# A change to a kernel

A Trainium2 kernel in Tile. Each change is traced through the code before it is run; then its result is given, and at the end why.

## The inputs

From the reference program:

~~~python
D_MODEL = 1024
BATCH = 1
SEQ = 128
DEPTH = 1
DEC_BATCH = 1
DEC_SEQ = 1024
PAST_LEN = 128
GRID_W = 64
D_RNN = 1024
N_LRU_HEADS = 4
LRU_HEAD_DIM = D_RNN // N_LRU_HEADS
LRU_C = 8.0
CONV_W = 4
CONV_LEFT = 2
CONV_RIGHT = 1
D_FNET = 512
N_FNET_GROUPS = 8
FNET_GROUP_DIM = D_FNET // N_FNET_GROUPS
N_IN = 2 * D_RNN + D_FNET + 2 * D_MODEL
D_FF = ((8 * D_MODEL + 3 * 256 - 1) // (3 * 256)) * 256
EPS = 1e-6
kernel_name = "hybrid_rglru_fnet_diffusion_step"
_drawn_inputs = setup_inputs
def setup_inputs(seed: int = 0) -> dict:
    key = jax.random.key(seed)
    ks = jax.random.split(key, 26)
    f32 = jnp.float32
    nrm = lambda k, s, sc: jax.random.normal(k, s, f32) * sc
    u = jax.random.uniform(ks[15], (DEPTH, 2, D_RNN), f32, minval=0.9, maxval=0.999)
    a0 = u ** (1.0 / LRU_C)
    lru_lambda = jnp.log(a0) - jnp.log1p(-a0)
    return {
        "x_prompt": nrm(ks[0], (BATCH, SEQ, D_MODEL), 1.0),
        "x_sample": nrm(ks[1], (DEC_BATCH, DEC_SEQ, D_MODEL), 1.0),
        "state_lru": nrm(ks[2], (DEC_BATCH, DEPTH, 2, D_RNN), 0.5),
        "c": nrm(ks[3], (DEC_BATCH, D_MODEL), 1.0),
        "c_ctx": nrm(ks[4], (D_MODEL,), 1.0),
        "norm1_g": 1.0 + nrm(ks[5], (DEPTH, D_MODEL), 0.02),
        "norm2_g": 1.0 + nrm(ks[6], (DEPTH, D_MODEL), 0.02),
        "ada_w": nrm(ks[7], (DEPTH, D_MODEL, 6 * D_MODEL), 0.02),
        "ada_b": nrm(ks[8], (DEPTH, 6 * D_MODEL), 0.02),
        "w_in": nrm(ks[9], (DEPTH, D_MODEL, N_IN), D_MODEL ** -0.5),
        "b_in": nrm(ks[10], (DEPTH, N_IN), 0.02),
        "conv_w": nrm(ks[11], (DEPTH, CONV_W, D_RNN), CONV_W ** -0.5),
        "conv_b": nrm(ks[12], (DEPTH, D_RNN), 0.02),
        "lru_wa": nrm(ks[13], (DEPTH, 2, N_LRU_HEADS, LRU_HEAD_DIM, LRU_HEAD_DIM), LRU_HEAD_DIM ** -0.5),
        "lru_ba": nrm(ks[14], (DEPTH, 2, D_RNN), 0.02),
        "lru_wx": nrm(ks[16], (DEPTH, 2, N_LRU_HEADS, LRU_HEAD_DIM, LRU_HEAD_DIM), LRU_HEAD_DIM ** -0.5),
        "lru_bx": nrm(ks[17], (DEPTH, 2, D_RNN), 0.02),
        "lru_lambda": lru_lambda,
        "w_lru_out": nrm(ks[18], (DEPTH, D_RNN, D_MODEL), D_RNN ** -0.5),
        "w_fnet_out": nrm(ks[19], (DEPTH, D_FNET, D_MODEL), D_FNET ** -0.5),
        "w_out": nrm(ks[20], (DEPTH, D_MODEL, D_MODEL), D_MODEL ** -0.5),
        "ffn_w_in": nrm(ks[21], (DEPTH, D_MODEL, 2 * D_FF), D_MODEL ** -0.5),
        "ffn_w_out": nrm(ks[22], (DEPTH, D_FF, D_MODEL), D_FF ** -0.5),
        "final_g": 1.0 + nrm(ks[23], (D_MODEL,), 0.02),
    }
def setup_inputs(seed=0):
    import zlib
    import numpy as np
    out = dict(_drawn_inputs(seed))
    spreads = {}
    factors = {'norm1_g': 4.608, 'norm2_g': 7.801, 'lru_ba': 8.0, 'lru_bx': 7.469, 'final_g': 2.907}
    for name, (base, spread) in spreads.items():
        noise = np.random.default_rng([zlib.crc32(name.encode()), seed]).standard_normal(out[name].shape)
        drawn = base * np.exp(spread * noise) if base else spread * noise
        out[name] = __import__('jax').numpy.asarray(drawn.astype(out[name].dtype))
    for name, factor in factors.items():
        out[name] = (out[name] * factor).astype(out[name].dtype)
    return out
~~~

## The kernel

This version passes the check below. Parts that the changes do not touch are left out, as marked.

~~~python
import math
import sys
from contextlib import ExitStack
import numpy as np
import concourse.bass as bass
import concourse.tile as tile
from concourse import mybir
from concourse._compat import with_exitstack
F32 = mybir.dt.float32
F32R = mybir.dt.float32r
AF = mybir.ActivationFunctionType
ALU = mybir.AluOpType
PSUM = bass.MemoryType.PSUM
DRAM = bass.MemoryType.DRAM
P = 128
D = 1024
KD = D // P
LAT = 1024
CTX = 128
T = LAT + CTX
CH = T // 3
H = T // 2
# ... lines 23 to 30 stand in the diff
EPS = 1e-6
NT = 33
MARGIN = 2.0
_VECS = [("n1g", 8), ("n2g", 8), ("fg", 8), ("b_in", 36), ("cw", 32), ("cb", 8), ("ba", 16), ("bx", 16),
         ("lam", 16), ("st", 16), ("ada_b", 48), ("c", 16)]
VOFF, NV = {}, 0
# ... lines 37 to 40 left out
    return ap.rearrange("p (c n) -> p c n", c=3)
class Step:
    def __init__(self, t, pe, post=None, pieces=(), pre=None, before=None, quiet=False):
        self.t, self.pe, self.post, self.pieces, self.pre, self.before = t, pe, post, list(pieces), pre, before
        self.quiet, self.after = quiet, None
# ... lines 46 to 52 stand in the diff
    lp = ctx.enter_context(tc.tile_pool(name="lp", bufs=4))
    tp = ctx.enter_context(tc.tile_pool(name="tp", bufs=NT))
    sm = ctx.enter_context(tc.tile_pool(name="sm", bufs=2))
    psa = ctx.enter_context(tc.tile_pool(name="psa", bufs=2, space=PSUM))
    dr = ctx.enter_context(tc.tile_pool(name="dr", bufs=1, space=DRAM))
    pools, open_pools = {}, {}
    def open_pool(key, *defs, **kw):
        for g in reversed(open_pools.pop(key, [])):
            g.__exit__(None, None, None)
        gs = [tc.tile_pool(name=n, bufs=b, reuse_waits="tile", **kw) for n, b in defs]
        for (n, _), g in zip(defs, gs):
            pools[n.rstrip("0123456789")] = g.__enter__()
        open_pools[key] = gs
    def close_pools():
        for key in list(open_pools):
            open_pool(key)
    scope = {"w": 0}
    def scope_w(n):
        scope["w"] = n
        open_pool("w", *([("wraw%d" % n, 4), ("who%d" % n, 5)] if n == 1 else [("wraw%d" % n, 3), ("whl%d" % n, 3)]))
# ... lines 73 to 75 left out
    held = []
# ... lines 77 to 79 left out
    def TT(name, dt=F32, shape=(P, T)):
        t = tp.tile(list(shape), dt, name=name, tag="T")
        held.append(t)
        return t
    def LL(name, shape=(P, T)):
        return lp.tile(list(shape), F32, name=name, tag="L")
    def Z(name="z"):
        return pools["psz"].tile([P, 3, 512], F32, name=name, tag="z")
    def G(name="g"):
        return pools["psg"].tile([P, 2, 512], F32, name=name, tag="g")
    def A(name="a"):
        return psa.tile([P, 512], F32, name=name, tag="a")
# ... lines 92 to 94 left out
    sgb_d = dr.tile([KD, P, T], F32, name="sgb_d")
    gbob_d = dr.tile([KD, P, T], F32, name="gbob_d")
# ... lines 97 to 116 left out
    def V(name, i=0, n=1):
# ... lines 118 to 140 left out
    pieces, scopes = [], []
    state = {"dma": 0, "prep": 0}
    raws, hls = {}, {}
    class Item:
        def __init__(self, dma, prep, scope):
            self.dma, self.prep, self.scope = dma, prep, scope
    def raw_tile():
        return pools["wraw"].tile([P, 1024], F32, name="wr", tag="wr")
    def piece_dma(i):
        src = pieces[i]
# ... lines 151 to 156 left out
    cost = {"A": 0.0, "D": 0.0}
    def piece_prep(i):
        if isinstance(pieces[i], Item):
            hls[i] = pieces[i].prep()
            return
        r = raws.pop(i)
        h = pools["whl"].tile([P, 2, 1024], F32R, name="hl", tag="hl")
        nc_a.copy(h[:, 0], r)
        nc_v.tensor_sub(h[:, 1], r, h[:, 0].bitcast(F32))
        hls[i] = h
        cost["A"] += 1.1
        cost["D"] += 1.25
    def advance(dma_to, prep_to):
        end = next((i for i in range(state["prep"], len(pieces)) if scopes[i] != scope["w"]), len(pieces))
        prep_to = min(prep_to, end)
        dma_to = min(dma_to, end)
        while state["prep"] < prep_to:
            if state["dma"] <= state["prep"]:
                piece_dma(state["dma"])
                state["dma"] += 1
            piece_prep(state["prep"])
            state["prep"] += 1
# ... lines 179 to 186 stand in the diff
            for i, (w, xx) in enumerate(passes):
                for c in range(3):
                    nc_t.matmul(ps[:, c, :CH], w, xx[:, c * CH:(c + 1) * CH],
                                start=(k == first and i == 0), stop=(k == last and i == 2))
    def split(src, hi, lo, eng=None):
        (eng or nc_v.tensor_copy)(hi, src)
        nc_v.tensor_sub(lo, src, hi.bitcast(F32))
    def token_tiles(lo, hi):
        out = []
        for a in range(lo, hi, P):
            n = min(P, hi - a)
            out.append((a + n - P, P - n, a, n))
        return out
    def stat_mean(acc, *spans):
        st = A("st")
        for t, (a, _, _, _) in enumerate(q for s in spans for q in token_tiles(*s)):
            nc_t.matmul(st[:, 2 * t:2 * t + 2], acc[:, a:a + P], omean[:], start=True, stop=True)
# ... lines 204 to 212 left out
    def stat_bcast(rr, dst, skip=None):
# ... lines 214 to 226 left out
        nc_v.tensor_tensor(na, nl, lam, op=ALU.min)
# ... lines 228 to 230 left out
        nc_v.tensor_scalar(e2, ey, 2.0, None, op0=ALU.add)
# ... lines 232 to 244 left out
        nc_v.tensor_scalar(pm, nl, 0.0, None, op0=ALU.max)
        nc_v.scalar_tensor_tensor(spp, ser, 2.0, pm, op0=ALU.mult, op1=ALU.add)
        nc_v.tensor_scalar(spn, spp, -8.0, None, op0=ALU.mult)
        nc_v.tensor_scalar(spp, spp, 8.0, None, op0=ALU.mult)
    hhi, hlo = [None] * KD, [None] * KD
    def ada_split(q):
        hl = []
# ... lines 252 to 261 left out
        ps = A("adaps")
# ... lines 263 to 304 left out
    bg = []
    def drain(n=0):
        while len(bg) > n:
            bg.pop(0)[0]()
    def zpost_sigmoid_spill(dst, bi):
        def post(ps, m):
            s = TT("sg")
            nc_a.activation(v3(s[:]), ps[:, :, :CH], AF.Sigmoid, bias=V("b_in", bi + m))
            nc_p.dma_start(dst[m], s[:])
            cost["A"] += 1.3
        return post
    def zstep(piece, post, m, hi=None, lo=None, free=False):
        box = {}
        def pe(hl):
            ps = Z()
            box["ps"] = ps
            mm3(ps, hl[0], lambda k: k, range(KD), hi or hhi, lo or hlo, 0, KD - 1)
            if free:
                (hi or hhi).clear()
                (lo or hlo).clear()
# ... lines 325 to 366 left out
    def xr_post(ps, b):
# ... lines 368 to 370 left out
        bias = V("b_in", b)
# ... lines 372 to 375 left out
        cw = [V("cw", 8 * k + b) for k in range(4)]
# ... lines 377 to 389 left out
    def gate_steps(b):
        box = {}
        steps = []
        hd = b // 2
        for g in range(4):
            def pe(hl, g=g):
                ps = Z()
                box["ps"] = ps
                if g == 0:
                    box["hl"] = hl[0]
                mm3(ps, box["hl"], lambda k, g=g: 2 * g + k - 2 * hd, (2 * hd, 2 * hd + 1), xchi, xclo,
                    2 * hd, 2 * hd + 1)
            def post(g=g):
                t = TT(f"g{b}_{g}")
                d = g // 2
                nc_a.activation(v3(t[:]), box["ps"][:, :, :CH], AF.Sigmoid,
                                bias=V("ba" if g % 2 == 0 else "bx", 8 * d + b))
                box["g", g] = t
                cost["A"] += 1.3
                if g == 3:
                    bg.extend(lru_tasks(b, box))
                    if b % 2 == 1:
                        for q in (b - 1, b):
                            del xchi[q], xclo[q]
            steps.append(Step(2.95, pe, post, [gatew[b // 2, b % 2]] if g == 0 else [], quiet=g < 3))
        return steps
    def lru_tasks(b, box):
# ... lines 417 to 437 left out
        def f_scan(d):
# ... lines 439 to 444 left out
            else:
# ... lines 446 to 451 left out
                nc_v.tensor_copy(stt[:, 8 + b:9 + b], sq[d][:, LAT:LAT + 1])
        def f_rec():
            nc_v.tensor_add(sq[0], sq[0], sq[1])
        def f_p():
            nc_v.tensor_mul(sq[0], sq[0], e["gel"])
            nc_p.dma_start(p_d[b], sq[0][:])
            del xc[b]
            for q in (a, sq, r, gi):
                q.clear()
            box.clear()
            e.clear()
        seq = [(f_load, 0, 0)]
        for f, ca, cd in ((f_exp, 1.35, 0), (f_tanh, 1.35, 0), (f_ix, 0, 1.35), (f_sq, 0, 0.7), (f_m2, 0, 1.35),
                          (f_sqrt, 1.3, 0), (f_scan, 0, 3.1)):
            for d in range(2):
                seq.append(((lambda f=f, d=d: f(d)), ca, cd))
        seq.append((f_rec, 0, 1.35))
        seq.append((f_p, 0, 1.35))
        return seq
# ... lines 471 to 489 stand in the diff
                    rh = hl_k[:, 0, (k % 4) * 256:(k % 4) * 256 + 256]
                    rl = hl_k[:, 1, (k % 4) * 256:(k % 4) * 256 + 256]
                    th, tl = hhi[k][:, t * P:(t + 1) * P], hlo[k][:, t * P:(t + 1) * P]
                    nc_t.matmul(ps, th, rh, start=(k == 0), stop=False)
                    nc_t.matmul(ps, th, rl, start=False, stop=False)
                    nc_t.matmul(ps, tl, rh, start=False, stop=(k == KD - 1))
# ... lines 496 to 502 stand in the diff
                nc_v.tensor_add(xs[t // 4][:, t % 4:t % 4 + n, :], z, bias.to_broadcast([P, n, 256]))
            cost["D"] += 3.5
# ... lines 505 to 633 stand in the diff
            t = LL("pl")
            nc_s.dma_start(t[:], p_d[k])
            lbox["p", k] = t
        def g(k):
            if k + 1 < KD:
# ... lines 639 to 646 stand in the diff
        q = lbox.pop(("gbob", m))
        nc_v.tensor_mul(v3(s[:]), ps[:, :, :CH], v3(s[:]))
        nc_v.tensor_add(s, s, q)
        for h in range(2):
            sc = s[:, h * H:(h + 1) * H]
            t = mx[h][m] = TT("mx", F32R, (P, 2, H))
            nc_a.copy(t[:, 0], sc)
            nc_v.tensor_sub(t[:, 1], sc, t[:, 0].bitcast(F32))
        cost["D"] += 4.2
        cost["A"] += 1.4
    x2 = [None] * KD
    acc2 = {}
    def resid(dst, ps, gq, m, src, lo, hi):
        e = min(hi, LAT)
        nc_v.scalar_tensor_tensor(dst[:, lo:e], ps[:, :e - lo], mods[:, gq, 0, m:m + 1], src[:, lo:e],
                                  op0=ALU.mult, op1=ALU.add)
        if e < hi:
            nc_v.scalar_tensor_tensor(dst[:, e:hi], ps[:, e - lo:hi - lo], mods[:, gq, 1, m:m + 1], src[:, e:hi],
                                      op0=ALU.mult, op1=ALU.add)
# ... lines 666 to 669 left out
    def accum_sq(m, lo, hi, add, new=None):
# ... lines 671 to 679 left out
    def mm_half(ps, w, ks, xs, first=True, last=True):
# ... lines 681 to 688 left out
    def wo_step(m, half):
        box = {}
        lo = half * H
        def pe(hl):
            if half == 0:
                w = hl[0]
                if m >= 5:
                    lbox["wo", m] = w
            else:
                w = lbox.pop(("wo", m)) if m >= 5 else hl[0]
            ps = box["ps"] = G()
            mm_half(ps, lambda e, k: w[:, e, k * P:(k + 1) * P], range(KD), lambda k: (mx[half][k][:, 0], mx[half][k][:, 1]))
            if m == (4 if half else KD - 1):
                mx[half][:] = [None] * KD
                if half:
                    scope_w(1)
        def post():
            src = lbox.pop(("x", m, half))
# ... lines 707 to 721 left out
        def pre():
# ... lines 723 to 732 left out
    def norm2_bcast(half):
# ... lines 734 to 739 left out
        dst, skip = [], []
# ... lines 741 to 754 left out
        def f(k):
            norm2_scale(k, 0)
            t = bop[k] = TT("b1", F32R, (P, 2, H))
            o = x2[k][:, :H]
            nc_a.activation(t[:, 0], o, AF.Identity, bias=mods[:, 1, 0, k:k + 1])
            nc_v.scalar_tensor_tensor(t[:, 1], o, mods[:, 1, 0, k:k + 1], t[:, 0].bitcast(F32), op0=ALU.add,
                                      op1=ALU.subtract)
            norm2_shift(k, 0)
        return [((lambda k=k: f(k)), 1.6, 1.6) for k in (1, 5, 2, 6, 3, 7, 0, 4)]
    def norm2_tasks1():
        def f(q):
            for k in (q, q + 4):
                norm2_scale(k, 1)
                norm2_shift(k, 1)
            b12, b2 = x2[q][:, H:], x2[q + 4][:, H:]
            t = b22[q] = TT("b22", F32R, (P, 2, H))
            nc_a.copy(t[:, 0], b2)
            nc_v.tensor_sub(x2[q][:, :H], b12, x2[q][:, :H])
            nc_v.tensor_sub(b12, b2, b12)
            nc_v.tensor_sub(t[:, 1], b2, t[:, 0].bitcast(F32))
        def g(q):
            b2 = x2[q + 4][:, H:]
            nc_v.tensor_sub(b2, b2, x2[q][:, :H])
            nc_v.tensor_sub(x2[q + 4][:, :H], x2[q + 4][:, :H], b2)
            for k in (q, q + 4):
                thi[k] = TT("thi", F32R, (P, 2, H))
                tlo[k] = TT("tlo", F32R, (P, 2, H))
                split(two(x2[k][:]), thi[k], tlo[k][:], nc_a.copy)
                x2[k] = None
# ... lines 784 to 788 left out
        def f(k):
            if name == "B11":
                return bop[k][:, 0], bop[k][:, 1]
            if name == "B21":
                return bop[k + 4][:, 0], bop[k + 4][:, 1]
            if name == "B22":
                return b22[k][:, 0], b22[k][:, 1]
            q, c = {"T1": (k, 0), "T3": (k, 1), "T4": (k + 4, 0), "T2": (k + 4, 1)}[name]
            return thi[q][:, c], tlo[q][:, c]
# ... lines 798 to 803 left out
    def unit_items(j, rest):
# ... lines 805 to 812 left out
        def parts(src):
# ... lines 814 to 843 left out
        tail = [Item(no, lambda: parts(un.x[:, 512:]), 1), Item(no, lambda: parts(un.x[:, 0:512]), 1),
                Item(no, lambda: parts(un.a2[:, 512:]), 1), Item(no, s4_, 1)]
        return s2 + tail if rest else head + s2 + a12 + tail
    def unit_steps(j, rest=None, W=None):
# ... lines 848 to 851 left out
            def pe(hl):
                if first:
                    setattr(un, grp, G())
                w = hl[0]
                mm_half(getattr(un, grp), lambda e, k: w[:, e, k * P:(k + 1) * P], range(4), x_of(x), first)
# ... lines 857 to 868 left out
            nc_v.tensor_add(two(un.w1[:, 0:H]), ps("be"), two(un.w1[:, 0:H]))
# ... lines 870 to 897 left out
        for n, item in zip(order, items):
            grp, x, first, post = todo[n]
# ... lines 900 to 913 left out
    def fo_step(gi, m):
# ... lines 915 to 917 left out
        box = {}
        def pe(hl):
            ps = Z()
            box["ps"] = ps
            if m % per == 0:
                fbox["w"] = hl[0]
            mm3(ps, fbox["w"], lambda j: (m % per) * n + j - js[0], js, shi, slo, js[0], js[-1])
        def post():
            resid2(x2[m], box["ps"], 3, m, x2[m])
            resid(x2[m], box["ps"][:, 2, :], 3, m, x2[m], 768, T)
            cost["D"] += 1.6
            nxt = GRPS[gi + 1]
            if m % 2 == 0 and m // 2 < len(nxt):
                s_load(nxt[m // 2])
            if m % 2 == 1 and m // 2 < len(nxt):
                s_split(nxt[m // 2])
            if m == KD - 1:
                for j in js:
                    del shi[j], slo[j]
        def pre():
# ... lines 938 to 940 left out
        return Step(1.47 * n, pe, post, [w_ff[gi - 1, m // 2] if n == 4 else w_ff2[m // 4]] if m % per == 0 else [],
                    pre=pre)
    SPANS = ((640, T), (0, CH), (CH, 640))
    def last_step(si, ms):
        lo, hi = SPANS[si]
        js = GRPS[-1]
        box = {}
# ... lines 948 to 969 left out
        def post():
            for b, m in enumerate(ms):
                resid(x2[m], box["ps"][:, b, :], 3, m, x2[m], lo, hi)
            for m in ms:
                accum_sq(m, lo, hi, nc_v.tensor_add if (si == 2 and m > 5) or (si == 1 and m > 5) else nc_p.tensor_add, TT)
        return Step(0.0, pe, post, [w_ff[len(GRPS) - 2, q] for q in range(3)] if si == 0 and ms[0] == 0 else [])
    def final_bcast(si):
        lo, hi = SPANS[si]
        a = A("bc")
        nb["bc"] = a
        stat_bcast(nb["rr"], [a[:, t * P:(t + 1) * P] for t in range((hi - lo) // P)])
    def final_out(si, groups=((0,), (1,), (2,), (3,), (4,), (5,), (6,), (7,)), bc=None):
        lo, hi = SPANS[si]
        bc = nb["bc"] if bc is None else bc
        for ks in groups:
            t = TT("yt", shape=(P, len(ks), hi - lo))
            for i, k in enumerate(ks):
                nc_v.scalar_tensor_tensor(t[:, i], x2[k][:, lo:hi], V("fg", k), bc[:, :hi - lo], op0=ALU.mult,
                                          op1=ALU.mult)
            nc_s.dma_start(y_out[ks[0]:ks[-1] + 1, :, lo:hi].rearrange("k p n -> p k n"), t[:])
    steps = []
    for m in range(KD):
        steps.append(zstep(w_in[8 + m], yr_post, m))
    gbp = zpost_sigmoid_spill(sgb_d, 28)
    gap = zpost_sigmoid_spill(sga_d, 20)
# ... lines 995 to 1001 stand in the diff
        steps.append(g())
# ... lines 1003 to 1020 stand in the diff
    wo1[6].cap, wo1[7].cap = 1, 0
    steps += wo1
    wo2 = [wo_step(m, 1) for m in (7, 6, 5, 0, 1, 2, 3, 4)]
    wo2[0].cap, wo2[1].cap = 0, 1
    wo2[1].before = lambda: norm2_sum(0)
    p1 = wo2[1].pe
    wo2[1].pe = lambda hl: (p1(hl), norm2_bcast(0))
    wo2[2].before = lambda: (bg.extend(norm2_tasks0()), drain(7))
    for q, n in ((3, 5), (4, 4), (5, 3), (6, 2), (7, 0)):
        wo2[q].before = lambda n=n: drain(n)
    for q in wo2:
        q.quiet = True
    steps += wo2
    pu = [unit_steps(j, None, (lambda: TT("w1")) if j > 1 else (lambda: LL("w1"))) for j in range(NPRE)]
    order = [(0, 1), (1, 1), (0, 2), (1, 2), (2, 1), (3, 1), (2, 2), (4, 1), (3, 2), (5, 1), (4, 2), (5, 2)]
    pre_items = {}
    for i, (j, n) in enumerate(order):
# ... lines 1038 to 1046 left out
        elif i < 10:
            st.before = lambda n=9 - i: drain(n)
        steps.append(st)
    steps[-1].before = drain
# ... lines 1051 to 1073 left out
    for gi, js in enumerate(GRPS):
        if gi + 1 < len(GRPS):
            for m in range(KD):
                steps.append(fo_step(gi, m))
            if gi == 0:
                steps[-KD].before = lambda: open_pool("z", ("psz2", 2), space=PSUM)
            continue
        for si in range(3):
            ss = [last_step(si, ms) for ms in ((0, 1, 2), (3, 4, 5), (6, 7))]
            if si == 0:
                ss[0].before = acc2.clear
            elif si == 1:
                ss[1].before = lambda: nb.update(rr=stat_sum(acc2["a"], *SPANS[0]))
                q1 = ss[1].pe
                ss[1].pe = lambda hl, p1=q1: (p1(hl), final_bcast(0))
                ss[2].before = lambda: final_out(0)
            else:
                q1 = ss[1].pe
                ss[1].pe = lambda hl, p1=q1: (p1(hl), final_bcast(1))
                ss[2].before = lambda: final_out(1, [(0, 1), (2, 3)])
            steps += ss
    ends = []
    for s in steps:
        pieces.extend(s.pieces)
# ... lines 1098 to 1105 stand in the diff
    x_load(0, 1)
    zz = [None] * 4
    accs = {}
    def square(k):
        if k == 0:
            accs["a"] = LL("acc")
            nc_a.activation(accs["a"], x[0], AF.Square)
        else:
            sq = LL("sq")
            nc_a.activation(sq, x[k], AF.Square)
            (nc_p if k < 6 else nc_v).tensor_add(accs["a"], accs["a"], sq)
    def bias_row(q0):
        ps = A("bw")
        for q in (q0, q0 + 1):
            n = 0
            for k in range(KD):
                for i in range(2):
                    nc_t.matmul(ps[:4, (q - q0) * P:(q - q0 + 1) * P], b4[:, k, :], hls[q][:, i, k * P:(k + 1) * P],
# ... lines 1124 to 1145 left out
    ps = ada_mm(ada_split(1))
# ... lines 1147 to 1189 left out
    for k in range(KD):
# ... lines 1191 to 1195 left out
        if k == 3:
            row = bias_row(2)
            zc.append(TT("zc"))
            nc_v.tensor_mul(v3(zc[2][:]), zz[2][:, :, :CH], v3(bct[:]))
            del hls[2]
# ... lines 1201 to 1204 left out
    zc.append(TT("zc"))
    nc_v.tensor_mul(v3(zc[3][:]), zz[3][:, :, :CH], v3(bct[:]))
    for q in range(2):
        nc_v.tensor_mul(zc[q], zc[q], bct)
    for q in range(4):
        block_out(q, zc[q])
    zc.clear()
    zz.clear()
    del hls[3], bct, rr, st, row
    bg.append((softplus, 0, 5.0))
    bg.extend(ada_tasks())
    tP = 0.0
    cost["A"] = cost["D"] = 10.0
    for i in range(4, len(steps)):
        s = steps[i]
        if i + 1 < len(steps) and steps[i + 1].pre is not None and not getattr(steps[i + 1], "pd", False):
            steps[i + 1].pd = True
            steps[i + 1].pre()
        prep_to = ends[i] + s.cap
        advance(prep_to + (5 if scope["w"] == 1 else 2), prep_to)
        if s.before is not None:
            s.before()
        hl = [hls[q] for q in range(ends[i] - len(s.pieces), ends[i])]
        s.pe(hl)
        for q in list(hls):
            if q < ends[i]:
                del hls[q]
        del hl
        cost["A"] = max(cost["A"], tP)
        cost["D"] = max(cost["D"], tP)
# ... lines 1235 to 1244 left out
        if s.after is not None:
            s.after()
        steps[i] = None
    nc_p.dma_start(st_out, stt[:])
# ... lines 1249 to 1256 left out
def _dft(n):
    j = np.arange(n)
    th = 2.0 * np.pi * ((j[:, None] * j[None, :]) % n) / n
    return np.cos(th), -np.sin(th)
def _consts():
    c16, s16 = _dft(16)
    c64, s64 = _dft(64)
# ... lines 1264 to 1274 stand in the diff
def _cols(v):
    v = np.asarray(v).reshape(-1, P)
    return v.T
def kernel(**inputs):
    import concourse.bacc as _bacc
# ... lines 1280 to 1282 left out
    g = {k: np.asarray(v) for k, v in inputs.items()}
    xs = np.concatenate([g["x_sample"][0], g["x_prompt"][0]], axis=0)
    xT = xs.T.reshape(KD, P, T)
    c2 = np.stack([g["c"][0], g["c_ctx"]], axis=0)
    vecs = np.concatenate([
# ... lines 1288 to 1290 left out
        c2.reshape(2, KD, P).transpose(2, 1, 0).reshape(P, 16)], axis=1)
    aw = g["ada_w"][0]
    ada1 = aw[:, :2048].reshape(4, 2, P, 2, 4, 256).transpose(4, 0, 2, 1, 3, 5).reshape(4, 4, P, 2, 512)
    ada2 = aw.T.reshape(6, 8, P, D)
    w_in = g["w_in"][0]
    w_xf = w_in[:, 2048:2560].reshape(2, 4, P, 2, 256).transpose(3, 0, 2, 1, 4).reshape(2, 2, P, 1024)
# ... lines 1297 to 1311 stand in the diff
    nc = _bacc.Bacc("TRN2", target_bir_lowering=False, num_devices=1)
    arrays, args = {}, []
    for name, a in arrs.items():
        a = np.ascontiguousarray(a)
        arrays[f"in_{name}_dram"] = a
        args.append(nc.dram_tensor(f"in_{name}_dram", a.shape, _mybir.dt.from_np(a.dtype), kind="ExternalInput").ap())
    for i, shape in enumerate([(KD, P, T), (P, 16)]):
        args.append(nc.dram_tensor(f"out_{i}_dram", shape, F32, kind="ExternalOutput").ap())
# ... lines 1320 to 1322 left out
    yT = r.results[0]["out_0_dram"].reshape(D, T)
    y = np.ascontiguousarray(yT.T)
    st = r.results[0]["out_1_dram"].reshape(P, 2, KD).transpose(1, 2, 0).reshape(1, 1, 2, D)
    return (y[LAT:].reshape(1, CTX, D), y[:LAT].reshape(1, LAT, D), np.ascontiguousarray(st))
~~~

## The check

Each version is built for the chip and then run in the instruction-level simulator with its race detector on. The run must end, and the outputs must be finite and agree with the reference within bounds. A version can fail by a data race, a semaphore race, a deadlock, NaN or inf, wrong values, a read of memory that it has not written, or a refusal by the build. The simulator fills memory that was never written with NaN and refuses most reads of bytes that still belong to an earlier tile. Tile gives a tile its slot at its first write; tiles of one tag take their slots in the order in which the code first writes them, while other ready work may be reordered; a deadlock over slots is found when the kernel is built.

## Change 1, to the kernel above

~~~diff
--- before.py
+++ after.py
@@ -23,8 +23,9 @@
 HC = H // 2
 NPRE = 6
 NW = 33
-ND = 16 * NW
-NF = ND + CTX
+NC = 34
+C2 = 2 * NC
+NF = 8 * NW + NC
 FF = 2816
 NJ = FF // P
 GRPS = [[0, 1]] + [list(range(s, s + 4)) for s in range(2, NJ, 4)]
@@ -46,7 +47,7 @@
         self.cap = 3 - max(1, len(self.pieces))
 @with_exitstack
 def kernel_body(ctx: ExitStack, tc: tile.TileContext, xT, vecs, cbc, bfb, ada1, ada2, w_in, w_xf, gatew,
-                         w_lru, w_fnet, w_out, w_uv, w_ff, w_ff2, dftc, dftx, identd, y_out, st_out):
+                         w_lru, w_fnet, w_fnq, w_out, w_uv, w_ff, w_ff2, dftc, dftx, identd, y_out, st_out):
     nc = tc.nc
     nc_v, nc_a, nc_p, nc_t, nc_s = nc.vector, nc.scalar, nc.gpsimd, nc.tensor, nc.sync
     cst = ctx.enter_context(tc.tile_pool(name="cst", bufs=1))
@@ -179,8 +180,13 @@
         while state["dma"] < dma_to:
             piece_dma(state["dma"])
             state["dma"] += 1
+    woven = []
+    def weave():
+        for f in woven.pop(0) if woven else ():
+            f()
     def mm3(ps, hl, wk, ks, xhi, xlo, first, last):
         for k in ks:
+            weave()
             whi = hl[:, 0, wk(k) * P:(wk(k) + 1) * P]
             wlo = hl[:, 1, wk(k) * P:(wk(k) + 1) * P]
             passes = ((whi, xhi[k]), (whi, xlo[k]), (wlo, xhi[k]))
@@ -471,19 +477,23 @@
     fx = {}
     F = {}
     fhi, flo = [None] * 4, [None] * 4
+    nyq = {}
     def xf_before():
         drain()
-        fx["dc"] = TT("dc", shape=(P, 900))
+        fx["dc"] = TT("dc", shape=(P, 836))
         nc_s.dma_start(fx["dc"][:], dftc)
-        fx["dx"] = TT("dx", shape=(P, 768))
-        nc_s.dma_start(fx["dx"][:, :256], dftx)
-        nc_s.dma_start(fx["dx"][:, 256:], bfb[0:1, :].to_broadcast([P, 512]))
+        fx["dx"] = TT("dx", shape=(P, 968))
+        nc_s.dma_start(fx["dx"][:, :456], dftx)
+        nc_s.dma_start(fx["dx"][:, 456:], bfb[0:1, :].to_broadcast([P, 512]))
+        fx["uc"] = TT("uc", shape=(P, 4, 2 * C2))
+        fx["vb"] = TT("vb", shape=(P, 2, 4, P))
     def xf_step(hf):
         box = {}
         def pe(hl):
             zs = [Z(), Z()]
             box["zs"] = zs
             for t in range(9):
+                weave()
                 ps = zs[t // 6][:, (t % 6) // 2, (t % 2) * 256:(t % 2) * 256 + 256]
                 for k in range(KD):
                     hl_k = hl[k // 4]
@@ -496,7 +506,7 @@
         def post():
             xs = [TT(f"X{hf}{q}", shape=(P, 4, 256)) for q in range(3)]
             fx["X", hf] = xs
-            bias = fx["dx"][:, None, 256 + 256 * hf:512 + 256 * hf]
+            bias = fx["dx"][:, None, 456 + 256 * hf:712 + 256 * hf]
             for t in range(0, 9, 2):
                 n = 2 if t < 8 else 1
                 z = box["zs"][t // 6][:, (t % 6) // 2, :n * 256].rearrange("p (a b) -> p a b", a=n)
@@ -505,129 +515,211 @@
             box.clear()
         return Step(23.5, pe, post, [w_xf[hf, 0], w_xf[hf, 1]], before=xf_before if hf == 0 else None)
     def dft_a(ct):
-        def pe(hl):
+        c0 = (ct % 2) * P
+        def part(q):
             X = fx["X", ct // 2]
-            c0 = (ct % 2) * P
-            u = TT("u", shape=(P, 2, NW, 16))
-            uv = u.rearrange("p c w r -> p c r w")
-            for q in range(4):
-                ps = A()
-                for e in range(2):
-                    i = 2 * q + e
-                    nc_t.matmul(ps[:, e * 4 * NW:(e + 1) * 4 * NW], X[i // 4][:, i % 4, c0:c0 + P],
-                                fx["dc"][:, 0:4 * NW], start=True, stop=True)
-                pv = ps[:, :8 * NW].rearrange("p (e c r w) -> p c e r w", e=2, c=2, r=2)
-                for c in range(2):
-                    o = uv[:, c, 4 * q:4 * q + 4, :].rearrange("p (e r) w -> p e r w", e=2)
-                    (nc_v.tensor_copy if c else nc_a.copy)(o, pv[:, c])
-            fx["U", ct] = u
-            uc = TT("uc", shape=(P, 256))
+            if q == 0:
+                fx["U", ct] = TT("u", shape=(P, 2, NW, 16))
+            uv = fx["U", ct].rearrange("p c w r -> p c r w")
             ps = A()
-            nc_t.matmul(ps[:, :256], X[2][:, 0, c0:c0 + P], fx["dx"][:, 0:256], start=True, stop=True)
-            nc_v.tensor_copy(uc, ps[:, :256])
-            fx["Uc", ct] = uc
+            for e in range(2):
+                i = 2 * q + e
+                nc_t.matmul(ps[:, e * 4 * NW:(e + 1) * 4 * NW], X[i // 4][:, i % 4, c0:c0 + P],
+                            fx["dc"][:, 0:4 * NW], start=True, stop=True)
+            pv = ps[:, :8 * NW].rearrange("p (e c r w) -> p c e r w", e=2, c=2, r=2)
+            for c in range(2):
+                o = uv[:, c, 4 * q:4 * q + 4, :].rearrange("p (e r) w -> p e r w", e=2)
+                (nc_v.tensor_copy if c else nc_a.copy)(o, pv[:, c])
+            cost["A"] += 0.5
+            cost["D"] += 0.5
+        def ctx_part():
+            X = fx["X", ct // 2]
+            ps = A()
+            nc_t.matmul(ps[:, :2 * C2], X[2][:, 0, c0:c0 + P], fx["dx"][:, 0:2 * C2], start=True, stop=True)
+            nc_v.tensor_copy(fx["uc"][:, ct, :], ps[:, :2 * C2])
             if ct % 2 == 1:
                 del fx["X", ct // 2]
-            cost["A"] += 2.0
-            cost["D"] += 2.4
-        return Step(2.6, pe)
+            cost["D"] += 0.4
+        return [lambda q=q: part(q) for q in range(4)] + [ctx_part]
     def dft_b(ct):
-        def pe(hl):
-            u = fx.pop(("U", ct)).rearrange("p c w r -> p c (w r)")
-            va = TT("va", shape=(P, 4, 256))
-            vb = TT("vb", shape=(P, 256))
+        def part(q):
+            pair, o = ct // 2, ct % 2
+            u = fx["U", ct].rearrange("p c w r -> p c (w r)")
             dc = fx["dc"]
-            for q in range(3):
-                ps = A()
-                n = 2 if q < 2 else 1
-                m = P if q < 2 else 16
-                for e in range(n):
-                    j = 2 * q + e
-                    o = ps[:m, e * 256:(e + 1) * 256]
-                    nc_t.matmul(o, u[:, 0, P * j:P * j + m], dc[:, 132:388], start=True, stop=False)
-                    nc_t.matmul(o, u[:, 1, P * j:P * j + m], dc[:, 388:644], start=False, stop=True)
-                if q < 2:
-                    (nc_a.copy if q else nc_v.tensor_copy)(va[:, 2 * q:2 * q + 2, :],
-                                                           ps[:].rearrange("p (e n) -> p e n", e=2))
-                else:
-                    nc_v.tensor_copy(vb[:m, :], ps[:m, :256])
-            fx["V", ct] = (va, vb)
-            cost["A"] += 0.7
-            cost["D"] += 1.1
-        return Step(4.3, pe)
-    def dft_c(ct):
-        def pe(hl):
-            va, vb = fx.pop(("V", ct))
-            uc = fx.pop(("Uc", ct))
-            f = TT(f"F{ct}", shape=(P, NF))
-            F[ct] = f
+            if o == 0 and q < 2:
+                fx["va", pair, q] = TT("va", shape=(P, 2, 4, P))
+            n = 2 if q < 2 else 1
+            m = P if q < 2 else 16
+            dst = fx["va", pair, q] if q < 2 else fx["vb"][:, pair:pair + 1]
+            ps = A()
+            pv = ps.rearrange("p (e i n) -> p e i n", e=2, i=2)
+            for e in range(n):
+                j = 2 * q + e
+                for i in range(2):
+                    nc_t.matmul(pv[:m, e, i, :], u[:, i, P * j:P * j + m], dc[:, 132 + i * P:132 + (i + 1) * P],
+                                start=True, stop=True)
+            nc_a.copy(dst[:m, :, 0:2, o * 64:o * 64 + 64], pv[:m, :n, :, 0:64])
+            nc_v.tensor_copy(dst[:m, :, 2:4, o * 62:o * 62 + 62], pv[:m, :n, :, 64:126])
+            for i in range(2):
+                nc_v.tensor_copy(dst[:m, :, 3 - i, 124 + 2 * o:126 + 2 * o], pv[:m, :n, i, 126:128])
+            if q == 2:
+                del fx["U", ct]
+            cost["A"] += 0.5
+            cost["D"] += 0.9
+        return [lambda q=q: part(q) for q in range(3)]
+    def dft_c(pair, odd):
+        def grid_part():
+            f = F[pair, odd] = LL("F", (P, 2, NF))
             dc = fx["dc"]
-            fr = f[:, :ND].rearrange("p (r w) -> p r w", w=NW)
+            re, im = (3, 2) if odd else (0, 1)
             ps = A()
             for e in range(4):
+                va = fx["va", pair, e // 2]
                 o = ps[:, e * P:(e + 1) * P]
-                nc_t.matmul(o, va[:, e, 0:P], dc[:, 644:772], start=True, stop=False)
-                nc_t.matmul(o, va[:, e, P:256], dc[:, 772:900], start=False, stop=True)
-            nc_a.copy(fr[:, :, 0:32].rearrange("p r (j w) -> p j r w", j=4),
-                      ps[:].rearrange("p (j r w) -> p j r w", j=4, w=8))
+                nc_t.matmul(o, va[:, e % 2, re, :], dc[:, 580:708], start=True, stop=False)
+                nc_t.matmul(o, va[:, e % 2, im, :], dc[:, 708:836], start=False, stop=True)
+            pv = ps[:].rearrange("p (j h r w) -> p h j r w", j=4, h=2, w=8)
+            for h in range(2):
+                (nc_v.tensor_copy if h else nc_a.copy)(
+                    f[:, h, :8 * NW].rearrange("p (r w) -> p r w", w=NW)[:, :, 0:32].rearrange(
+                        "p r (j w) -> p j r w", j=4), pv[:, h])
+            cost["A"] += 0.5
+            cost["D"] += 0.5
+        def rest_part():
+            f = F.pop((pair, odd))
+            dc, dx, vb, uc = fx["dc"], fx["dx"], fx["vb"], fx["uc"]
+            re, im = (3, 2) if odd else (0, 1)
             ps = A()
             o = ps[:, :16]
-            nc_t.matmul(o, vb[:16, 0:P], dc[:16, 644:772:8], start=True, stop=False)
-            nc_t.matmul(o, vb[:16, P:256], dc[:16, 772:900:8], start=False, stop=True)
-            o = ps[:, 64:192]
-            nc_t.matmul(o, dc[:, 132:260], uc[:, 0:P], start=True, stop=False)
-            nc_t.matmul(o, dc[:, 388:516], uc[:, P:256], start=False, stop=True)
-            nc_v.tensor_copy(fr[:, :, 32:33], ps[:, :16].rearrange("p (r w) -> p r w", w=1))
-            nc_v.tensor_copy(f[:, ND:NF], ps[:, 64:192])
-            cost["A"] += 0.7
-            cost["D"] += 0.7
-        return Step(2.6, pe)
-    def f_split():
-        fx.clear()
-        for ct in range(4):
-            fhi[ct] = TT(f"fhi{ct}", F32R, (P, NF))
-            flo[ct] = TT(f"flo{ct}", F32R, (P, NF))
-            split(F.pop(ct), fhi[ct], flo[ct], nc_a.copy)
-        cost["A"] += 4.4
-        cost["D"] += 5.2
+            nc_t.matmul(o, vb[:16, pair, re, :], dc[:16, 580:708:8], start=True, stop=False)
+            nc_t.matmul(o, vb[:16, pair, im, :], dc[:16, 708:836:8], start=False, stop=True)
+            o = ps[:, 64:64 + C2]
+            if odd:
+                seq = [(dx[:, 136 + 62 * (1 - t):264 + 62 * (1 - t)], uc[:, 2 * pair + t, C2:]) for t in range(2)]
+                seq += [(dx[:, 326 + 2 * (1 - t):454 + 2 * (1 - t)], uc[:, 2 * pair + t, :C2]) for t in range(2)]
+            else:
+                seq = [(dc[:, 388 + 64 * (1 - t):516 + 64 * (1 - t)], uc[:, 2 * pair + t, :C2]) for t in range(2)]
+            for i, (w, xx) in enumerate(seq):
+                nc_t.matmul(o, w, xx, start=(i == 0), stop=(i == len(seq) - 1))
+            for h in range(2):
+                nc_v.tensor_copy(f[:, h, :8 * NW].rearrange("p (r w) -> p r w", w=NW)[:, :, 32:33],
+                                 ps[:, 8 * h:8 * h + 8].rearrange("p (r w) -> p r w", w=1))
+            nc_v.tensor_copy(f[:, :, 8 * NW:], ps[:, 64:64 + C2].rearrange("p (h n) -> p h n", h=2))
+            if odd:
+                for r in (0, 32, 64):
+                    nc_s.dma_start(nyq["f"][r + 4 * pair:r + 4 * pair + 4], f[124:128])
+            i = 2 * pair + odd
+            fhi[i] = TT(f"fhi{i}", F32R, (P, 2, NF))
+            flo[i] = TT(f"flo{i}", F32R, (P, 2, NF))
+            split(f, fhi[i], flo[i], nc_a.copy)
+            if odd:
+                for q in range(2):
+                    del fx["va", pair, q]
+                if pair == 1:
+                    fx.clear()
+                    x_, r = nyq["x"], nyq.pop("f")
+                    nc_a.copy(x_[:72], r[:72])
+                    nc_v.tensor_sub(x_[32:40], r[32:40], x_[32:40].bitcast(F32))
+            cost["A"] += 1.0
+            cost["D"] += 1.5
+        return [grid_part, rest_part]
+    def nyq_before():
+        nyq["x"] = TT("nqx", F32R, (P, 2, NF))
+        nyq["f"] = TT("nqf", F32, (P, 2, NF))
+        nc_p.memset(nyq["f"][:72], 0.0)
+        r = LL("nqr", (P, 1024))
+        nc_p.memset(r[:72], 0.0)
+        for o in (0, 32, 64):
+            nc_s.dma_start(r[o:o + 8], w_fnq)
+        w = nyq["w"] = TT("nqw", F32R, (P, 1024))
+        nc_a.copy(w[:72], r[:72])
+        nc_v.tensor_sub(w[64:72], r[64:72], w[64:72].bitcast(F32))
+        cost["A"] += 1.1
+        cost["D"] += 1.2
     lbox = {}
     def load_l(key, src):
         t = LL("ld")
         nc_s.dma_start(t[:], src)
         lbox[key] = t
-    def ob_step(m):
+    ob_op = {}
+    def ob_item(m):
         box = {}
-        def pe(hl):
-            ps = Z()
-            box["ps"] = ps
-            for k in range(4):
-                w = [[hl[0][:, e, (4 * r + k) * P:(4 * r + k + 1) * P] for e in range(2)] for r in range(2)]
-                parts = [(0, 0, lambda f: f[:, 0:10 * NW], 10 * NW), (0, 1, lambda f: f[:, 10 * NW:], NF - 10 * NW),
-                         (1, 2, lambda f: f[:, :ND].rearrange("p (r w) -> p r w", w=NW)[:, :, 1:NW], 512)]
-                for r, c, cols, n in parts:
-                    for i, (we, x_) in enumerate(((0, fhi), (0, flo), (1, fhi))):
-                        nc_t.matmul(ps[:, c, :n], w[r][we], cols(x_[k]),
-                                    start=(k == 0 and i == 0), stop=(k == 3 and i == 2))
-        def post():
-            g = TT("gbob")
-            s = lbox.pop(("sgb", m))
+        def dma():
+            box["r"] = raw_tile()
+            nc_s.dma_start(box["r"][:], w_fnet[m])
+        def prep():
+            if m % 2 == 0:
+                ob_op[m // 2] = pools["whl"].tile([P, 2, 1024], F32R, name="hl", tag="hl")
+            h, r = ob_op[m // 2], box.pop("r")
+            s = LL("fe", (P, 512))
+            nc_v.tensor_add(s[:, 0:256], r[:, 0:256], r[:, 256:512])
+            nc_v.tensor_sub(s[:, 256:512], r[:, 512:768], r[:, 768:1024])
+            o = slice((m % 2) * 512, (m % 2) * 512 + 512)
+            nc_a.copy(h[:, 0, o], s)
+            nc_v.tensor_sub(h[:, 1, o], s, h[:, 0, o].bitcast(F32))
+            cost["A"] += 0.6
+            cost["D"] += 1.6
+            return h
+        return Item(dma, prep, 0)
+    def ob_steps(m):
+        box = {}
+        def part(odd, hl):
+            w = ob_op[m // 2]
             ps = box["ps"]
-            grid = lambda t: t[:, :LAT].rearrange("p (r w) -> p r w", w=64)
-            g3, s3 = grid(g), grid(s)
-            nc_v.tensor_mul(g3[:, 0:10, 0:NW], ps[:, 0, :10 * NW].rearrange("p (r w) -> p r w", w=NW),
-                            s3[:, 0:10, 0:NW])
-            nc_v.tensor_mul(g3[:, 10:16, 0:NW], ps[:, 1, :6 * NW].rearrange("p (r w) -> p r w", w=NW),
-                            s3[:, 10:16, 0:NW])
-            nc_v.tensor_mul(g[:, LAT:], ps[:, 1, 6 * NW:6 * NW + CTX], s[:, LAT:])
-            pv = ps[:, 2, :].rearrange("p (r w) -> p r w", w=32)[:, :, :31]
-            nc_v.tensor_mul(g3[:, 15:0:-1, 63:32:-1], pv[:, 1:16, :], s3[:, 15:0:-1, 63:32:-1])
-            nc_v.tensor_mul(g3[:, 0:1, 63:32:-1], pv[:, 0:1, :], s3[:, 0:1, 63:32:-1])
-            nc_p.dma_start(gbob_d[m], g[:])
-            cost["D"] += 2.2
+            for k in range(2):
+                for i, (we, x_) in enumerate(((0, fhi), (0, flo), (1, fhi))):
+                    o = (m % 2) * 512 + odd * 256 + k * P
+                    for c in range(2):
+                        nc_t.matmul(ps[:, c, :NF], w[:, we, o:o + P], x_[2 * k + odd][:, c, :],
+                                    start=(not odd and k == 0 and i == 0), stop=(odd == 1 and k == 1 and i == 2),
+                                    skip_group_check=odd == 1)
+        def pe_e(hl):
+            box["ps"] = G()
+            part(0, hl)
+            for c in range(2):
+                nc_t.matmul(box["ps"][:, c, :NF], nyq["w"][:72, m * P:(m + 1) * P], nyq["x"][:72, c, :], start=False,
+                            stop=True)
+        def post_e():
+            box["e"] = TT("eb", shape=(P, 2, NF))
+            nc_a.copy(box["e"], box["ps"][:, :2, :NF])
+            cost["A"] += 0.8
+        def pe_o(hl):
+            part(1, hl)
+            if m % 2 == 1:
+                del ob_op[m // 2]
             if m == KD - 1:
                 fhi.clear()
                 flo.clear()
-        return Step(5.9, pe, post, [w_fnet[m]], pre=lambda: load_l(("sgb", m), sgb_d[m]))
+                nyq.clear()
+        def post_o():
+            g = TT("gbob")
+            s = lbox.pop(("sgb", m))
+            ps, eb = box["ps"], box["e"]
+            half = lambda t: t[:, :LAT].rearrange("p (h r w) -> p h r w", h=2, w=64)
+            rows = lambda t: t[:, :2, :8 * NW].rearrange("p h (r w) -> p h r w", w=NW)
+            ctx_ = lambda t: t[:, :2, 8 * NW:NF]
+            n = LAT + C2
+            d = TT("df", shape=(P, 16 * NW + C2))
+            nc_v.scalar_tensor_tensor(d[:, :16 * NW].rearrange("p (h n) -> p h n", h=2), eb[:, :, :8 * NW], 2.0,
+                                      ps[:, :2, :8 * NW], op0=ALU.mult, op1=ALU.subtract)
+            nc_v.scalar_tensor_tensor(d[:, 16 * NW:].rearrange("p (h n) -> p h n", h=2), ctx_(eb), 2.0, ctx_(ps),
+                                      op0=ALU.mult, op1=ALU.subtract)
+            for h in range(2):
+                nc_v.tensor_mul(half(g)[:, h, :, 0:NW], rows(ps)[:, h], half(s)[:, h, :, 0:NW])
+            nc_v.tensor_mul(g[:, LAT:n].rearrange("p (h n) -> p h n", h=2), ctx_(ps),
+                            s[:, LAT:n].rearrange("p (h n) -> p h n", h=2))
+            dv = d[:, :16 * NW].rearrange("p (r w) -> p r w", w=NW)[:, :, 1:32]
+            grid = lambda t: t[:, :LAT].rearrange("p (r w) -> p r w", w=64)
+            g3, s3 = grid(g), grid(s)
+            nc_v.tensor_mul(g3[:, 15:0:-1, 63:32:-1], dv[:, 1:16, :], s3[:, 15:0:-1, 63:32:-1])
+            nc_v.tensor_mul(g3[:, 0:1, 63:32:-1], dv[:, 0:1, :], s3[:, 0:1, 63:32:-1])
+            k = CTX - C2
+            nc_v.tensor_mul(g[:, n:][:, ::-1], d[:, 16 * NW + 1:16 * NW + 1 + k], s[:, n:][:, ::-1])
+            nc_p.dma_start(gbob_d[m], g[:])
+            cost["D"] += 3.2
+            box.clear()
+        return (Step(1.95, pe_e, post_e, [ob_item(m), ob_item(m + 1)] if m % 2 == 0 else []),
+                Step(1.65, pe_o, post_o, pre=lambda: load_l(("sgb", m), sgb_d[m])))
     phi, plo = [None] * KD, [None] * KD
     def p_tasks():
         def f(k):
@@ -639,8 +731,8 @@
                 f(k + 1)
             phi[k] = TT(f"phi{k}", F32R)
             plo[k] = TT(f"plo{k}", F32R)
-            split(lbox.pop(("p", k)), phi[k], plo[k])
-        return [((lambda: f(0)), 0, 0)] + [((lambda k=k: g(k)), 0, 2.1) for k in range(KD)]
+            split(lbox.pop(("p", k)), phi[k], plo[k], nc_a.copy)
+        return [((lambda: f(0)), 0, 0)] + [((lambda k=k: g(k)), 1.2, 1.4) for k in range(KD)]
     mx = [[None] * KD, [None] * KD]
     def oa_post(ps, m):
         s = lbox.pop(("sga", m))
@@ -995,7 +1087,7 @@
     gs = [zstep(w_in[28 + m], gbp, m) for m in range(KD)] + [zstep(w_in[20 + m], gap, m, free=m == KD - 1) for m in range(KD)]
     def g():
         return gs.pop(0)
-    steps += [g() for _ in range(4)]
+    steps += [g() for _ in range(3)]
     for hd in range(4):
         steps.append(zstep(w_in[2 * hd], xr_post, 2 * hd))
         steps.append(zstep(w_in[2 * hd + 1], xr_post, 2 * hd + 1))
@@ -1003,18 +1095,35 @@
         steps.extend(gate_steps(2 * hd))
         steps.append(g())
         steps.extend(gate_steps(2 * hd + 1))
-    steps += [xf_step(0), g(), dft_a(0), xf_step(1), dft_b(0), dft_a(1), g(), dft_c(0), dft_b(1), dft_a(2), g(), dft_c(1), dft_b(2), dft_a(3), dft_c(2), dft_b(3), dft_c(3)]
-    gs[0].before = f_split
-    steps += gs
-    ob = [ob_step(m) for m in range(KD)]
-    ob[0].before = lambda: bg.extend(p_tasks())
-    steps += ob
+    xf0, xf1 = xf_step(0), xf_step(1)
+    da = [dft_a(ct) for ct in range(4)]
+    db = [dft_b(ct) for ct in range(4)]
+    dc = [[dft_c(pair, odd) for odd in range(2)] for pair in range(2)]
+    one = lambda fs: [[f] for f in fs]
+    steps += [xf0, g(), xf1]
+    xf1.before = lambda: woven.extend(one(da[0] + da[1][:4]))
+    tail = gs[:]
+    gs.clear()
+    tail[0].before = lambda: woven.extend([[da[1][4], db[0][0]]] + one(db[0][1:] + db[1] + da[2][:2]))
+    tail[1].before = lambda: (nyq_before(), woven.extend(one(da[2][2:4]) + [[da[2][4], da[3][0]]] + one(da[3][1:4])
+                                                         + [[da[3][4], dc[0][0][0]], [dc[0][0][1]]]))
+    tail[2].before = lambda: woven.extend(one(dc[0][1] + db[2] + db[3]))
+    tail[3].before = lambda: woven.extend(one(dc[1][0] + dc[1][1]))
+    steps += tail
+    ob = [ob_steps(m) for m in range(KD)]
+    ob[0][0].before = lambda: (open_pool("z", ("psg0", 3), space=PSUM), bg.extend(p_tasks()))
+    for m in range(KD):
+        ob[m][0].cap = 2
+    steps.append(ob[0][0])
+    for m in range(1, KD):
+        steps += [ob[m][0], ob[m - 1][1]]
+    steps.append(ob[-1][1])
     oa = []
     for m in range(KD):
         s = zstep(w_lru[m], oa_post, m, phi, plo, m == KD - 1)
         s.pre = lambda m=m: (load_l(("sga", m), sga_d[m]), load_l(("gbob", m), gbob_d[m]))
         oa.append(s)
-    oa[0].before = drain
+    oa[0].before = lambda: (drain(), open_pool("z", ("psz1", 2), space=PSUM))
     steps += oa
     wo1 = [wo_step(m, 0) for m in range(KD)]
     wo1[0].before = lambda: open_pool("z", ("psg1", 3), space=PSUM)
@@ -1098,8 +1207,8 @@
         ends.append(len(pieces))
     past = False
     for q in pieces:
-        past = past or isinstance(q, Item)
-        scopes.append(1 if isinstance(q, Item) else 2 if past else 0)
+        past = past or isinstance(q, Item) and q.scope == 1
+        scopes.append(q.scope if isinstance(q, Item) else 2 if past else 0)
     advance(2, 0)
     nc_v.tensor_add(sel, ident[:4, 0:2], ident[:4, 2:4])
     ada_load(1)
@@ -1264,11 +1373,13 @@
     c128, s128 = _dft(128)
     i2 = np.eye(2)
     a = [np.kron(i2, c64[:, :NW]), np.kron(i2, s64[:, :NW])]
-    cc, sc = np.kron(i2, c64), np.kron(i2, s64)
+    even, odd, nyq = np.kron(i2, c64[:, :32]), np.kron(i2, s64[:, 1:32]), np.kron(i2, c64[:, 32:33])
+    z = lambda n: np.zeros((P, n))
     cw, sw = [np.einsum("wv,rs->wrsv", np.eye(8), m).reshape(P, P) / 256.0 for m in (c16, -s16)]
-    dftc = np.concatenate(a + [cc, sc, -sc, cc, cw, sw], axis=1).astype(np.float32)
-    dftx = (np.concatenate([c128, s128], axis=1) / math.sqrt(128 * 64)).astype(np.float32)
-    return dftc, dftx, np.eye(P, dtype=np.float32)
+    dftc = np.concatenate(a + [even, odd, nyq, even, -odd, nyq, z(64), even, z(64), cw, sw], axis=1)
+    r = math.sqrt(128 * 64)
+    dftx = np.concatenate([c128[:, :C2] / r, s128[:, :C2] / r, z(62), -odd, z(66), z(126), nyq, z(2)], axis=1)
+    return dftc.astype(np.float32), dftx.astype(np.float32), np.eye(P, dtype=np.float32)
 def _blocks(w):
     k, n = w.shape
     return w.reshape(k // P, P, n // P, P).transpose(2, 1, 0, 3).reshape(n // P, P, k)
@@ -1297,15 +1408,21 @@
     w4 = np.stack([g["lru_wa"][0, 0], g["lru_wx"][0, 0], g["lru_wa"][0, 1], g["lru_wx"][0, 1]])
     gatew = w4.reshape(4, 4, 2, P, 2, P).transpose(1, 4, 3, 0, 2, 5).reshape(4, 2, P, 1024)
     wn = g["w_fnet_out"][0]
-    mirror = np.array([64 * q + (-r) % 64 for q in range(8) for r in range(64)])
-    w_fnet = np.concatenate([_blocks(wn), _blocks(wn[mirror])], axis=2)
+    rows = lambda f, q, n: np.concatenate([f(64 * g) for g in range(4 * q, 4 * q + 4)] + [np.zeros((n, D), wn.dtype)])
+    zero = np.zeros((1, D), wn.dtype)
+    parts = [[rows(lambda o: wn[o:o + 32], q, 0) for q in range(2)],
+             [rows(lambda o: np.concatenate([zero, wn[o + 63:o + 32:-1]]), q, 0) for q in range(2)],
+             [rows(lambda o: wn[o + 1:o + 32], q, 4) for q in range(2)],
+             [rows(lambda o: wn[o + 63:o + 32:-1], q, 4) for q in range(2)]]
+    w_fnet = np.concatenate([_blocks(np.concatenate(p)) for p in parts], axis=2)
+    w_fnq = wn[32::64]
     wf = g["ffn_w_out"][0]
     w_ff = wf[256:].reshape(5, 4, P, 4, 2, P).transpose(0, 3, 2, 4, 1, 5).reshape(5, 4, P, 1024)
     w_ff2 = wf[:256].reshape(2, P, 2, 4, P).transpose(2, 1, 3, 0, 4).reshape(2, P, 1024)
     dftc, dftx, ident = _consts()
     arrs = {
         "xT": xT, "vecs": vecs, "cbc": c2, "bfb": g["b_in"][0][2048:2560].reshape(1, 512), "ada1": ada1, "ada2": ada2,
-        "w_in": _blocks(w_in), "w_xf": w_xf, "gatew": gatew, "w_lru": _blocks(g["w_lru_out"][0]), "w_fnet": w_fnet,
+        "w_in": _blocks(w_in), "w_xf": w_xf, "gatew": gatew, "w_lru": _blocks(g["w_lru_out"][0]), "w_fnet": w_fnet, "w_fnq": w_fnq,
         "w_out": _blocks(g["w_out"][0]), "w_uv": _blocks(g["ffn_w_in"][0]), "w_ff": w_ff, "w_ff2": w_ff2,
         "dftc": dftc, "dftx": dftx, "ident": ident,
     }
~~~

### Trace

1. Hunks, in the diff's order.
 - Constants: `NC = 34`, `C2 = 68`, `NF = 8*33+34 = 298`.
 - Signature and `arrs`: `w_fnq` added after `w_fnet`.
 - `weave()` is called per k in `mm3` and per t in `xf_step`.
 - `xf_before`: `dc` 836, `dx` 968, `uc` and `vb` (tag T).
 - `dft_a/b/c`: lists of parts through `A()`; F moves to tag L.
 - `nyq_before`: three T tiles, one L tile.
 - `ob_item` and `ob_steps`: shared `hl` tile, `G()` accumulators, `eb`, `df`, `gbob`.
 - `p_tasks`: ACT copy and new costs.
 - Step list: woven lists, pools `psg0` and `psz1`.
 - Scopes from `q.scope`.
 - `_consts` and weight packing.

2. Argument order. `arrs` lists `w_fnet, w_fnq, w_out`; the signature has the same order. `w_fnq = wn[32::64]` is 8 by 1024, and the destination `r[o:o+8]` is 8 by 1024. This agrees.

3. Constant columns. `dftc`: 132 + (64+62+2) = 260; + 128 = 388; zeros to 452, even to 516, zeros to 580, cw to 708, sw to 836. `dftx`: 68+68 = 136; zeros to 198, -odd to 260, zeros to 326, zeros to 452, nyq to 454, zeros to 456. The bias then starts at 456 and ends at 968. All match the tiles and DMAs.
 Context slices: t=0 even is 452:580 (even, zeros), t=1 is 388:516 (zeros, even). Odd t=0 is 198:326 and t=1 is 136:264, putting the 62 columns at 0 and 62. Nyquist t=0 is 328:456 (nyq at 124), t=1 is 326:454 (at 126). Correct.

4. Are the signs right? The output is cch·Re − sch·Im, with s = −sin throughout. Slot 2 is u0·odd, slot 3 is u1·(−odd). `re, im = (3, 2)` gives −odd·u1·c16 − odd·u0·s16, which is −sch·Im. Nyquist uses `3 - i`: i=0 goes to slot 3 with c16, i=1 to slot 2 with −s16: Re. Even slots 0 and 1 give c16 and −s16: Re. The sign question closes.

5. Are `va` and `vb` fully written before their reads? For o=0 and 1: slots 0:2 columns 0:64 and 64:128; slots 2:4 columns 0:62 and 62:124; nyquist 124:126 and 126:128. All 128 columns are covered. `vb` is written and read on partitions :16 only. The bank holds 2·2·128 = 512 fp32, one bank.

6. Woven counts against the calls.
 - `xf1`: 5+4 = 9 entries, nine t.
 - `tail[0]`: 1 + 2+3+2 = 8.
 - `tail[1]`: 2+1+3+2 = 8.
 - `tail[2]`: 2+3+3 = 8.
 - `tail[3]`: 4 of 8.
 The number of g steps is 3 + 8 + 1 + 4 = 16, equal to `gs`. `da[2][0]` needs `fx["X", 1]` from the post of `xf1`, one step earlier; the lines that call posts (1235 to 1244) are left out, and the pool change at `wo1[0].before` in the passing code fits posts issued within their own step. `dc[0][0]` follows `db[0]` and `db[1]`; `dc[1]` follows `db[3]`. Order holds.

7. Nyquist tile. `nyq["f"][:72]` is zeroed; rows 4·pair at offsets 0, 32, 64 take `f[124:128]`. `x_` is hi everywhere, then lo at 32:40. `w` is hi, then lo at 64:72. The K=72 product is hi·hi + lo·hi + hi·lo, other rows zero. The VectorE inputs start in one quadrant. Gpsimd touches SBUF only. No unwritten partition is read.

8. `ob` weights. Each part has 256 rows (2·128, odd 2·(124+4)), so `w_fnet[m]` is 4·256 = 1024 wide, as the raw tile. `s[:, 0:256]` is the sum and 256:512 the difference; `o = (m%2)*512 + odd*256 + k*P` picks the same slices. The rows 124:128 of odd F meet zero weights. Correct.

9. PSUM accumulation. Pool `psg0` is 3 tiles of 2 banks, plus `psa` 2: 8 banks. Per m and c, one `start=True`; the even group ends with the nyquist matmul; ACT copies `box["ps"]` to `eb`; odd matmuls continue with `start=False`. Could the bits be lost? The Trainium skill's PSUM page states that a first matmul on that bank clears them, that a stop has no effect, and that a synchronised mid-group read is allowed. Nothing else starts a group in those banks while the tile lives. Tile orders the ACT read before the odd writes. `ps` then holds E+O and `d = 2E − (E+O) = E−O`.

10. Mirror. `g3[:, 15:0:-1, 63:32:-1]` is 15 by 31, `dv[:, 1:16]` is 15 by 31; row 0 likewise. Context: 128−68 = 60 columns, 127 down to 68, from `d` columns 529 to 588, context index 1 to 60. `df` is 528+68 = 596 wide. With 33 left columns and 31 mirrored, g is complete. `scalar_tensor_tensor` has one PSUM input only, as the PSUM page requires for VectorE.

11. `hl` slots (3). At `ob[2][0]` pairs 0, 1 and 2 are live: three. At `ob[6][0]` pairs 2 and 3 and two w_lru pieces make four; the fourth waits for `ob[5][1]`, which does not depend on it. Waiting, no cycle.

12. T slots (33). End of `tail[3]`: hhi/hlo 16, dc/dx/uc/vb 4, nqw/nqf 2, va 2, fhi/flo 8 = 32, with `nqx` first written last: 33. An sg tile in flight only delays, since its DMA needs nothing later. In `ob`: fhi/flo 8, nqx/nqw 2, phi/plo 16 = 26, plus eb 2, gbob, df: 30. It fits.

13. L slots (4). `pre` of `oa[1]` is called before `oa[0].before` drains, so sga0, gbob0, sga1 and gbob1 fill all four. If a `pl` load were still queued in `bg`, it would wait for tiles whose readers need phi: a cycle. D costs per m are 1.6·1 + 3.2 = 4.8 against 3.6 of PE time, so paced background work could run late. The pacing rule is in left-out lines 1235 to 1244, so whether tasks remain at the drain cannot be settled. The question stays open and gives a risk of D.

14. Remaining: `LL("F")` is 2384 bytes in a 4640-byte slot, and each F ends its split before the next begins. `past` now flips only for scope-1 items, so w_lru pieces after the `ob` items keep scope 0. This agrees.

15. Weighing. Algebra, indices, coverage and banks all close. The riskiest new access is the continued accumulation in `box["ps"]` after the `eb` copy, closed by `start=(not odd and k == 0 and i == 0)` and Tile's ordering. The one unclosed risk is the L-slot cycle at the drain, which rests on unprinted pacing. The forecast is a pass, with deadlock the likeliest alternative.

Verdict before the run: it passes the check (chance of passing: 62 in 100).

### Result

The version deadlocked.

~~~text
DeadlockException: Deadlock detected!
Tile pl_5679 (needed by I-5680, InstDMACopy from kernel.py::727) is waiting for a slot of tag 'L' of pool 'lp' (bufs=4); all of that tag's slots are held by ld_5643, ld_5645, ld_5670, ld_5672.
If the tiles on a line above must be live at the same time, raise bufs= for their tag or give some of them another tag.
  line 1437, in kernel: with _tile.TileContext(nc) as tc:
~~~

## Trying a fix

Step 13 found this: `ld_5643`, `ld_5645` and `ld_5670`, `ld_5672` are the sga and gbob loads of `oa[0]` and `oa[1]`, filling tag `L`'s four slots; `pl_5679` comes from the late `drain`. The drain must move before `pre` of `oa[0]`.

~~~diff
--- before.py
+++ after.py
@@ -1115,4 +1115,5 @@
     for m in range(KD):
         ob[m][0].cap = 2
+    ob[6][1].before = drain
     steps.append(ob[0][0])
     for m in range(1, KD):
~~~

Every `pl` tile is now written before sga0 and gbob0 are loaded. At the new drain only the sgb tiles of 6 and 7 hold `L`, leaving two slots for the load of k + 1 and the split of k. Tag `T` carries the 26 long-lived tiles, two eb tiles and released temporaries, under 33. The remaining risk is a wait in `oa` that the first deadlock hid. Chance of passing: 83 in 100.

The patched version passed the check.

The pass confirms that moving the background work ahead of `pre` of `oa[0]` cures the fault in the check; the patched version was not run on a chip. "The drain must move before `pre` of `oa[0]`" is too strong: by the loop, the step `ob[7][1]` would also precede `pre` of `oa[1]`. "only the sgb tiles" may omit a `pl` tile already loaded.

## Why change 1 failed

The deciding rule is in the code and the message: a tile waits until its tag has a free slot, and the loop calls `steps[i + 1].pre()` before `s.before()`. The four `ld` tiles are read only after products that need every `phi[k]` and `plo[k]`, and those are made from the `pl` tiles that wait for a slot. What likely protected the same `oa` order before the change was slack: the old `ob_step` had 5.9 of PE time against 2.2 in `post` and 1.25 in `piece_prep`, room for the old 2.1 of a split.

On a chip. The build stops while the instructions are being ordered, so no program exists and nothing reaches a chip.

The trace in hindsight. Step 13 described this very cycle and then let it go: "The question stays open and gives a risk of D." Step 15 ranked it below a pass because the pacing rule was out of sight.

What was missing is a comparison with the removed `ob_step`. The printed line `cost["D"] = max(cost["D"], tP)` never lowers the charge, so a steady excess accumulates: 38.4 charged over 28.8 of PE time across the eight blocks, before any split. That made unfinished tasks the likely case before the run. The message then shows that some were left, since a `pl` tile still waits after the loads of `oa[1]`, though the pacing lines themselves stay unseen.

No second fault showed. The patched version leaves the algebra, the indices and the banks as change 1 wrote them, and its pass agrees with what steps 3, 4, 9 and 10 concluded.

To carry over. When a change alters the length or the charges of the steps that pace background tasks, compare engine charge with step time before and after. If tasks may remain at a drain, count the slots already taken by loads issued ahead of that drain, and ask whether freeing them needs the drained tasks.
